# A change to a kernel

A Trainium2 kernel in Tile. Each change is traced through the code before it is run; then its result is given, and at the end why.

## The inputs

From the reference program:

~~~python
D_MODEL = 1024
BATCH = 1
SEQ = 512
DEPTH = 1
GRID_W = 64
CTX_LEN = 256
N_HEADS = 4
D_KEY = D_MODEL // 2
D_VAL = D_MODEL
HEAD_K = D_KEY // N_HEADS
HEAD_V = D_VAL // N_HEADS
DECAY_RANK = 16
DECAY_TAU = 16.0
CHUNK = 64
D_CONV = D_MODEL
CONV_W = 3
D_FF = ((-(-8 * D_MODEL // 3)) + 255) // 256 * 256
EPS = 1e-6
IN_SPLITS = (D_KEY, D_KEY, D_VAL, D_VAL, 2 * DECAY_RANK, D_CONV, D_CONV, D_CONV, D_MODEL, D_MODEL)
N_IN = sum(IN_SPLITS)
kernel_name = "hybrid_gla_shortconv_dit_block"
_drawn_inputs = setup_inputs
def setup_inputs(seed: int = 0) -> dict:
    key = jax.random.key(seed)
    ks = jax.random.split(key, 20)
    nrm = lambda k, shape, s: jax.random.normal(k, shape, jnp.float32) * s
    return {
        "x": nrm(ks[0], (BATCH, SEQ, D_MODEL), 1.0),
        "c": nrm(ks[1], (BATCH, D_MODEL), 1.0),
        "ctx": nrm(ks[2], (BATCH, CTX_LEN, D_MODEL), 1.0),
        "c_ctx": nrm(ks[3], (D_MODEL,), 1.0),
        "w_ada": nrm(ks[4], (DEPTH, D_MODEL, 6 * D_MODEL), 0.5 * D_MODEL ** -0.5),
        "b_ada": nrm(ks[5], (DEPTH, 6 * D_MODEL), 0.01),
        "g_mix": 1.0 + nrm(ks[6], (DEPTH, D_MODEL), 0.02),
        "w_in": nrm(ks[7], (DEPTH, D_MODEL, N_IN), D_MODEL ** -0.5),
        "w_dec_up": nrm(ks[8], (DEPTH, 2, DECAY_RANK, D_KEY), DECAY_RANK ** -0.5),
        "b_dec": nrm(ks[9], (DEPTH, 2, D_KEY), 0.1),
        "g_head": 1.0 + nrm(ks[10], (DEPTH, HEAD_V), 0.02),
        "w_gla_out": nrm(ks[11], (DEPTH, D_VAL, D_MODEL), D_VAL ** -0.5),
        "w_conv": nrm(ks[12], (DEPTH, CONV_W, D_CONV), CONV_W ** -0.5),
        "w_conv_out": nrm(ks[13], (DEPTH, D_CONV, D_MODEL), D_CONV ** -0.5),
        "w_mix_out": nrm(ks[14], (DEPTH, D_MODEL, D_MODEL), D_MODEL ** -0.5),
        "g_ffn": 1.0 + nrm(ks[15], (DEPTH, D_MODEL), 0.02),
        "w_ffn_in": nrm(ks[16], (DEPTH, D_MODEL, 2 * D_FF), D_MODEL ** -0.5),
        "w_ffn_out": nrm(ks[17], (DEPTH, D_FF, D_MODEL), D_FF ** -0.5),
        "g_final": 1.0 + nrm(ks[18], (D_MODEL,), 0.02),
    }
def setup_inputs(seed=0):
    import zlib
    import numpy as np
    out = dict(_drawn_inputs(seed))
    spreads = {}
    factors = {'ctx': 14.554,
     'c_ctx': 22.611,
     'b_ada': 4.45,
     'g_mix': 6.622,
     'w_dec_up': 3.214,
     'b_dec': 64.0,
     'g_head': 176.717,
     'g_ffn': 64.0,
     'g_final': 23.818}
    for name, (base, spread) in spreads.items():
        noise = np.random.default_rng([zlib.crc32(name.encode()), seed]).standard_normal(out[name].shape)
        drawn = base * np.exp(spread * noise) if base else spread * noise
        out[name] = __import__('jax').numpy.asarray(drawn.astype(out[name].dtype))
    for name, factor in factors.items():
        out[name] = (out[name] * factor).astype(out[name].dtype)
    return out
~~~

## The kernel

This version passes the check below. Parts that the changes do not touch are left out, as marked.

~~~python
from contextlib import ExitStack
import concourse.bass as bass
import concourse.tile as tile
from concourse import mybir
from concourse._compat import with_exitstack
from concourse.masks import make_identity
F32 = mybir.dt.float32
F32R = mybir.dt.float32r
BF16 = mybir.dt.bfloat16
U8 = mybir.dt.uint8
AF = mybir.ActivationFunctionType
ALU = mybir.AluOpType
PSUM = bass.MemoryType.PSUM
P = 128
D = 1024
KT = D // P
T = 512
TC = 256
NT = T // P
NC_ = TC // P
H = 4
HV = 256
CH = 64
DFF = 2816
FT = DFF // P
EPS = 1e-6
INV_TAU = 1.0 / 16.0
QSCALE = 128.0 ** -0.5
ORDER0 = "5 B 7 B 9 B 4 B 14 B 1 F0 5 B 1 kt0 1 A 4 F1 kv0 4 kt1 1 A 1 A 2 kv1 3 A 3 o 8 A 13 ot"
ORDER = "10 B 1 B 2 B 6 B 9 B 4 B F0 17 kt0 F1 A 2 kv0 2 kt1 11 kv1 A A 1 A A 2 o 33 ot"
ORDER3 = "3 B 4 B 3 B 12 B 4 B B 9 F1 F0 11 kt0 5 kv0 2 kt1 11 kv1 13 o 10 ot"
CQ, CK, CV, CG, CD = 0, 512, 1024, 2048, 3072
CCB, CCC, CCH, CGA, CGB = 3104, 4128, 5152, 6176, 7200
R_GM, R_GF, R_BA, R_GH, R_BD, R_WC, R_N = 0, 8, 16, 64, 66, 74, 98
@with_exitstack
def hybrid_block(ctx: ExitStack, tc: tile.TileContext, x, c, ctxt, c_ctx, w_ada, b_ada, g_mix, w_in,
# ... lines 37 to 42 left out
    cst = ctx.enter_context(tc.tile_pool(name="cst", bufs=1))
    wp = ctx.enter_context(tc.tile_pool(name="wp", bufs=3))
    up = ctx.enter_context(tc.tile_pool(name="up", bufs=1))
    sm = ctx.enter_context(tc.tile_pool(name="sm", bufs=4))
    ps = ctx.enter_context(tc.tile_pool(name="ps", bufs=8, space=PSUM))
    NU = 10
    NX = 29
    G3 = 4
    def u2(name, dt=F32, shape=(P, 512)):
        return up.tile(list(shape), dt, tag="u2", name=name, bufs=NU)
    def uv(name, dt=F32, shape=(P, 512)):
        return up.tile(list(shape), dt, tag="uv", name=name, bufs=6)
    def hbig(name):
        t = [up.tile([P, 4, T], F32R, tag="hb", name=f"{name}{i}", bufs=4) for i in range(4)]
        return t[:2], t[2:]
    def uh(name, dt=F32, shape=(P, 512)):
        return up.tile(list(shape), dt, tag="uh", name=name, bufs=8)
    def uo(name, dt=F32, shape=(P, 512)):
        return up.tile(list(shape), dt, tag="uo", name=name, bufs=8)
    def ux(name, dt=F32, shape=(P, 512)):
        return ep.tile(list(shape), dt, tag="ux", name=name, bufs=NX)
    def bank(name, shape=(P, 512)):
        return ps.tile(list(shape), F32, tag="ps", name=name, bufs=3)
    def gbank(name, shape=(P, 512)):
        return ps.tile(list(shape), F32, tag="pg", name=name, bufs=5)
    pinned = [False]
    def pin(ins):
        if pinned[0]:
            tc.keep_in_program_order(ins)
    class Pinned:
        def __init__(self, engine):
            self.engine = engine
        def __getattr__(self, op):
            return lambda *a, **k: pin(getattr(self.engine, op)(*a, **k))
    act_, dve = Pinned(nc.scalar), Pinned(nc.vector)
    def f32(ap):
        return ap.bitcast(F32)
    def split(src, hi, lo):
        act_.copy(hi, src)
        dve.tensor_sub(lo, src, f32(hi))
    def raw_unit(src, name):
        a, b = src.shape[0] // P, src.shape[1]
        r = wp.tile([P, a, b], F32, tag="raw", name=f"r_{name}", bufs=4)
        nc.sync.dma_start(r, src.rearrange("(a p) b -> p a b", p=P))
        return r
    def split_raw(r, name):
        shp = list(r.shape)
        hi = wp.tile(shp, F32R, tag="whi", name=f"h_{name}", bufs=4)
        lo = wp.tile(shp, F32R, tag="wlo", name=f"l_{name}", bufs=4)
        split(r, hi, lo)
        return hi, lo
    class Slab:
        def __init__(self, w, c0, n, name, k0=0, k1=KT):
            per = 1024 // n
            self.u = []
            for k in range(k0, k1, per):
                e = min(k + per, k1)
                hl = split_raw(raw_unit(w[k * P:e * P, c0:c0 + n], f"{name}_{k}"), f"{name}_{k}")
                self.u += [(hl, i) for i in range(e - k)]
            self.k0 = k0
        def at(self, k, cs):
            (hi, lo), i = self.u[k - self.k0]
            return hi[:, i, cs], lo[:, i, cs]
    pe_pinned = [False]
    def pe_pin(ins):
        if pinned[0] or pe_pinned[0]:
            tc.keep_in_program_order(ins)
    def mm(*a, **k):
        pe_pin(nc.tensor.matmul(*a, **k))
    def tr(*a):
        pe_pin(nc.tensor.transpose(*a))
    def mm3(o, a, b, start, stop):
        mm(o, a[0], b[0], start=start, stop=False)
        mm(o, a[0], b[1], start=False, stop=False)
        mm(o, a[1], b[0], start=False, stop=stop)
    def rstd_of(ss, n, width, name):
        r = sm.tile([P, n], F32, tag=f"rs{n}", name=f"rs_{name}")
        act_.activation(r, ss, AF.Sqrt, bias=eps, scale=1.0 / width)
        dve.reciprocal(r, r)
        return r
    c_rows = cst.tile([16, P], F32, name="c_rows")
    nc.sync.dma_start(c_rows[0:8, :], c.rearrange("o (r f) -> (o r) f", f=P))
    nc.sync.dma_start(c_rows[8:16, :], c_ctx.rearrange("(r f) -> r f", f=P))
    ident = cst.tile([P, P], F32, name="ident")
    make_identity(nc, ident)
    vrow = u2("vrow")
    vec = cst.tile([P, R_N], F32, name="vec")
    for r0, src in ((R_GM, g_mix), (R_GF, g_ffn), (R_BA, b_ada), (R_GH, g_head)):
        n = src.shape[1] // P
        nc.gpsimd.dma_start(vrow[r0:r0 + n, :P], src.rearrange("o (r f) -> (o r) f", f=P))
    nc.gpsimd.dma_start(vrow[R_BD:R_BD + 8, :P], b_dec[0].rearrange("d (r f) -> (d r) f", f=P))
    nc.gpsimd.dma_start(vrow[R_WC:R_WC + 24, :P], w_conv[0].rearrange("d (r f) -> (d r) f", f=P))
    eps = cst.tile([P, 1], F32, name="eps")
    nc.vector.memset(eps, EPS)
    ones = cst.tile([P, P], F32R, name="ones")
    smask = cst.tile([P, TC + T], BF16, name="smask")
    nc.vector.memset(smask, 1.0)
    nc.vector.memset(smask.rearrange("p (n c) -> p n c", c=CH)[:, :, 0:1], 0.0)
    zeros = cst.tile([P, T], BF16, name="zeros")
    nc.vector.memset(zeros, 0.0)
    masks = []
    for d in range(2):
# ... lines 145 to 152 left out
        mk = cst.tile([P, NT, P], U8, name=f"mask{d}")
        for s_ in range(NT):
            nc.vector.tensor_copy(mk[:, s_, :], m[:, :P])
        masks.append(mk)
    TP = []
    for d in range(2):
        t = cst.tile([P, NT, P], F32, name=f"TP{d}")
        nc.vector.memset(t, 0.0)
        TP.append(t)
    cps = bank("cps")
    nc.tensor.transpose(cps[:, :16], c_rows, ident[:16, :16])
    c2 = cst.tile([P, 16], F32, name="c2")
    silu_c = nc.scalar.activation(c2, cps[:, :16], AF.Silu)
    c2v = c2.rearrange("p (s k) -> p k s", s=2)
    hp = tc.alloc_tile_pool(name="hp", bufs=1)
    cw = hp.tile([P, KT, 32], F32, name="cw")
    nc.vector.memset(cw, 0.0)
    nc.vector.tensor_copy(cw[:, :, 0:2], c2v)
    sel = hp.tile([P, 2], F32, name="sel")
    nc.vector.tensor_add(sel, ident[:, 0:2], ident[:, 32:34])
    nc.vector.tensor_add(sel, sel, ident[:, 64:66])
    nc.vector.tensor_add(sel, sel, ident[:, 96:98])
    xsT = hp.tile([P, KT, T], F32, name="xsT")
    def token_load(i):
        if i < NT:
            xt = hp.tile([P, D], F32, tag="xt", name=f"xt{i}", bufs=4)
            nc.sync.dma_start(xt, x[i * P:(i + 1) * P, :])
        else:
            xt = wp.tile([P, D], F32, tag="raw", name=f"xt{i}", bufs=4)
            nc.sync.dma_start(xt, ctxt[(i - NT) * P:(i - NT + 1) * P, :])
        return xt
    def tokens(i, xt, dst, j):
        junk = u2(f"junk{i}", BF16, (P, D))
        ss = sm.tile([P, 1], F32, tag="ss", name=f"ss{i}")
        nc.scalar.activation(junk, xt, AF.Square, accum_out=ss)
        r = rstd_of(ss, 1, D, f"x{i}")
        nc.vector.tensor_scalar_mul(xt, xt, r)
        for hh_ in range(2):
            tp = gbank(f"xtp{i}_{hh_}", (P, 4, P))
            for k in range(4):
                tr(tp[:, k, :], xt[:, (hh_ * 4 + k) * P:(hh_ * 4 + k + 1) * P], ident)
            if hh_ == 0:
                nc.scalar.copy(dst[0][:, :, j * P:(j + 1) * P], tp)
            else:
                nc.vector.tensor_copy(dst[1][:, :, j * P:(j + 1) * P], tp)
    modT = cst.tile([P, KT, 2, 2], F32, name="modT")
    gs = cst.tile([P, KT, 2], F32, name="gs")
    def ada_load(p_):
        us = []
        for u_ in range(4):
            if u_ % 2 == 0:
                t = wp.tile([P, 2, 2, 256], F32, tag="raw", name=f"wa{p_}{u_}", bufs=4)
            else:
                t = hp.tile([P, 2, 2, 256], F32, tag="wa", name=f"wa{p_}{u_}", bufs=4)
            for a in range(2):
                k = 2 * u_ + a
                nc.sync.dma_start(t[:, a], w_ada[k * P:(k + 1) * P, :2 * D].rearrange("p (s f) -> p s f", s=2)[:, :, p_ * 256:(p_ + 1) * 256])
            us.append(t)
        return us
    def ada_rows(p_, us):
        rows = gbank(f"ada{p_}")
        for k in range(KT):
            g_ = 32 * (k % 4)
            mm(rows[g_:g_ + 32, :], cw[:, k, :], us[k // 2][:, k % 2].rearrange("p s f -> p (s f)"), start=k < 4, stop=k >= 4)
        rsb = u2(f"adar{p_}")
        nc.vector.tensor_copy(rsb, rows)
        return rsb
    hhi, hlo = hbig("h")
    h = [(hhi[k // 4][:, k % 4, :], hlo[k // 4][:, k % 4, :]) for k in range(KT)]
    hc = []
    def mod_split(src, f, j, hi, lo):
        g_, sh = gs[:, f, j:j + 1], modT[:, f, 0, j:j + 1]
        nc.scalar.activation(hi, src, AF.Identity, scale=g_, bias=sh)
        nc.vector.tensor_scalar(src, src, g_, sh, ALU.mult, ALU.add)
        nc.vector.tensor_sub(lo, src, f32(hi))
    def modulate(p_, rsb):
        cp = gbank(f"adac{p_}")
        for f_ in range(2):
            for s_ in range(2):
                o0 = (f_ * 2 + s_) * 2
                mm(cp[:, o0:o0 + 2], rsb[:, s_ * 256 + f_ * P:s_ * 256 + (f_ + 1) * P], sel, start=True, stop=True)
        fs = slice(2 * p_, 2 * p_ + 2)
        ba = vec[:, R_BA:R_BA + 2 * KT].rearrange("p (s f) -> p f s", s=2)
        nc.vector.tensor_tensor(modT[:, fs], cp[:, 0:8].rearrange("p (f s c) -> p f s c", f=2, s=2),
                                ba[:, fs, :].unsqueeze(3).broadcast_to([P, 2, 2, 2]), ALU.add)
        nc.vector.scalar_tensor_tensor(gs[:, fs, :], modT[:, fs, 1, :], 1.0,
                                       vec[:, R_GM + 2 * p_:R_GM + 2 * p_ + 2].unsqueeze(2).broadcast_to([P, 2, 2]), ALU.add, ALU.mult)
        for f in (2 * p_, 2 * p_ + 1):
            mod_split(xsT[:, f, :], f, 0, *h[f])
    def wdu_load():
        wraw = u2("wraw")
        whi_ = u2("wdhi", F32R)
        for d in range(2):
            for r in range(4):
                nc.gpsimd.dma_start(wraw[d * 64 + r * 16:d * 64 + r * 16 + 16, :], w_dec_up[0, d])
        nc.vector.tensor_copy(whi_, wraw)
        for d in range(2):
            a = d * 64
            nc.vector.tensor_copy(wdu[a:a + 32, :], f32(whi_)[a:a + 32, :])
            nc.vector.tensor_sub(wdu[a + 32:a + 64, :], wraw[a + 32:a + 64, :], f32(whi_)[a + 32:a + 64, :])
    wdu = cst.tile([P, 512], F32R, name="wdu")
    ddT = cst.tile([P, TC + T], F32R, name="ddT")
    def proj(slab, j, name, rhs=None, lo=0, n=T, o=None):
        o = bank(name) if o is None else o
        for _ in proj_steps(slab, j, o, rhs, lo, n):
            pass
        return o
    def proj_steps(slab, j, o, rhs=None, lo=0, n=T):
        rhs = rhs or h
        for k in range(KT):
            if k:
                yield
            mm3(o[:, lo:lo + n], slab.at(k, slice(j * P, (j + 1) * P)),
                (rhs[k][0][:, lo:lo + n], rhs[k][1][:, lo:lo + n]), k == 0, k == KT - 1)
    def run(steps):
        for _ in steps:
            pass
    pr = [dict(v=[None] * (NC_ + NT)) for _ in range(H)]
    stv = [u2(f"st{i}", F32, (P, 4, P)) for i in range(2)]
    def v_load(hd, q):
        return raw_unit(w_in[q * 512:(q + 1) * 512, CV + hd * HV:CV + (hd + 1) * HV], f"v{hd}_{q}")
    def v_split(hd, q, r):
        hi, lo = split_raw(r, f"v{hd}_{q}")
        pr[hd].setdefault("vw", []).extend((hi[:, i, :], lo[:, i, :]) for i in range(4))
    def kq_load(hd, q):
        t = wp.tile([P, 4, 256], F32, tag="raw", name=f"r_kq{hd}_{q}", bufs=4)
        nc.sync.dma_start(t[:, :, 0:P], w_in[q * 512:(q + 1) * 512, CK + hd * P:CK + (hd + 1) * P].rearrange("(a p) b -> p a b", p=P))
        nc.sync.dma_start(t[:, :, P:], w_in[q * 512:(q + 1) * 512, CQ + hd * P:CQ + (hd + 1) * P].rearrange("(a p) b -> p a b", p=P))
        return t
    def slab_split(store, key, q, r, name):
        if key not in store:
            store[key] = Slab.__new__(Slab)
            store[key].u, store[key].k0 = [], 0
        hl = split_raw(r, name)
        store[key].u += [(hl, i) for i in range(4)]
    def kq_split(hd, q, r):
        slab_split(pr[hd], "kq", q, r, f"kq{hd}_{q}")
    def v_tile(hd, i):
        units = pr[hd]["vw"]
        o = bank(f"v{hd}_{i}")
        for k in range(KT):
            yield
            a = hc[k] if i < NC_ else h[k]
            j = (i if i < NC_ else i - NC_) * P
            mm3(o[:, :HV], (a[0][:, j:j + P], a[1][:, j:j + P]), units[k], k == 0, k == KT - 1)
        v_done(hd, i, o)
    def v_done(hd, i, o):
        if i % 2 == 0:
            pr[hd]["vt", i // 2] = uv(f"v{hd}_{i // 2}", F32R, (P, 2, HV)), u2(f"vl{hd}_{i // 2}", F32R, (P, 2, HV))
        t = tuple(w_[:, i % 2, :] for w_ in pr[hd]["vt", i // 2])
        split(o[:, :HV], *t)
        pr[hd]["v"][i] = t
        if hd == 0:
            st = stv[i // 4][:, i % 4, :].rearrange("p (d m l r) -> p d m l r", d=2, m=2, l=2)
            ddr = o[:, HV:HV + 32].rearrange("p (d r) -> p d r", d=2)
            ddh = sm.tile([P, 2, 16], F32R, tag="ddh", name=f"ddh{i}", bufs=2)
            dve.tensor_copy(ddh, ddr)
            for m in range(2):
                dve.tensor_copy(st[:, :, m, 0, :], f32(ddh))
                dve.tensor_sub(st[:, :, m, 1, :], ddr, f32(ddh))
    def k_tile(hd, ctx_):
        if "kT" not in pr[hd]:
            pr[hd]["kT"] = gp.tile([P, TC + T], F32, tag="kT", name=f"kT{hd}", bufs=2)
        kT = pr[hd]["kT"]
        if ctx_:
            o = bank(f"kc{hd}")
            yield
            yield from proj_steps(pr[hd]["kq"], 0, o, hc, 0, TC)
            act_.copy(kT[:, :TC], o[:, :TC])
        else:
            o = bank(f"kl{hd}")
            yield
            yield from proj_steps(pr[hd]["kq"], 0, o)
            act_.copy(kT[:, TC:], o)
    def q_tile(hd):
        o = bank(f"q{hd}")
        yield
        yield from proj_steps(pr[hd]["kq"], 1, o)
        pr[hd]["qT"] = gp.tile([P, T], F32, tag="qT", name=f"qT{hd}", bufs=2)
        dve.tensor_scalar_mul(pr[hd]["qT"], o, QSCALE)
    def ddt(i):
        tp = gbank(f"ddt{i}")
        tr(tp[:, :P], stv[i // 4][:, i % 4, :], ident)
        nc.vector.tensor_copy(ddT[:, i * P:(i + 1) * P], tp[:, :P])
    NW = HV + 32
    def w0_load(p_):
        r = hp.tile([P, 2, NW + 256], F32, tag="wr", name=f"r_w0{p_}", bufs=2)
        for d0, c0, n in ((0, CV, HV), (HV, CD, 32), (NW, CK, P), (NW + P, CQ, P)):
            nc.sync.dma_start(r[:, :, d0:d0 + n], w_in[p_ * 256:(p_ + 1) * 256, c0:c0 + n].rearrange("(a p) b -> p a b", p=P))
        return r
    def w0_at(k, a, e):
        return tuple(w_[:, k % 2, a:e] for w_ in w0[k // 2])
    def gather_v(os, src, k):
        for i, o in enumerate(os):
            mm3(o[:, :NW], tuple(w_[:, i * P:(i + 1) * P] for w_ in src[k]), w0_at(k, 0, NW), k == 0, k == KT - 1)
    def gather(o, c0, src, k, n=T):
        mm3(o[:, :n], w0_at(k, c0, c0 + P), tuple(w_[:, :n] for w_ in src[k]), k == 0, k == KT - 1)
    w0 = []
    xts = [token_load(i) for i in range(NT)]
    was = {0: ada_load(0)}
    wr = w0_load(0)
    was[1] = ada_load(1)
    lat = (xsT[:, :4, :], xsT[:, 4:, :])
    vps = bank("vps")
    pe_pinned[0] = True
    for i in range(NT):
        tokens(i, xts[i], lat, i)
    tr(vps[:, :R_N], vrow[:R_N, :P], ident[:R_N, :R_N])
    nc.vector.tensor_copy(vec, vps[:, :R_N])
    rsb = ada_rows(0, was[0])
    modulate(0, rsb)
    w0.append(split_raw(wr, "w00"))
    vo = [(bank if i < 3 else gbank)(f"v0_{NC_ + i}") for i in range(NT)]
    ko, qo = gbank("kl0"), gbank("q0")
    wdu_load()
    def mod_ctx(f):
        t = uh(f"hc{f}", F32R, (P, 2, TC))
        mod_split(xcT[f // 4][:, f % 4, :], f, 1, t[:, 0, :], t[:, 1, :])
        hc.append((t[:, 0, :], t[:, 1, :]))
    for p_ in range(4):
        k = 2 * p_
        if p_ < 3:
            wr = w0_load(p_ + 1)
        if p_ < 2:
            was[p_ + 2] = ada_load(p_ + 2)
        if p_ == 3:
            xts = [token_load(NT + i) for i in range(NC_)]
            xcT = [wp.tile([P, 4, TC], F32, tag="raw", name=f"xcT{i}", bufs=4) for i in range(2)]
        gather_v(vo, h, k)
        gather(ko, NW, h, k)
        gather(qo, NW + P, h, k)
        if p_ < 3:
            rsb = ada_rows(p_ + 1, was[p_ + 1])
        else:
            for i in range(NC_):
                tokens(NT + i, xts[i], xcT, i)
            for f in range(KT):
                mod_ctx(f)
        gather_v(vo, h, k + 1)
        if p_ < 3:
            modulate(p_ + 1, rsb)
            w0.append(split_raw(wr, f"w0{p_ + 1}"))
        gather(ko, NW, h, k + 1)
        gather(qo, NW + P, h, k + 1)
    hp.release()
    gp = tc.alloc_tile_pool(name="gp", bufs=1)
    og = []
    vc = [gbank(f"v0_{i}") for i in range(NC_)]
    for k in range(3):
        gather_v(vc, hc, k)
    v_done(0, NC_, vo[0])
    kc = bank("kc0")
    kT0 = pr[0]["kT"] = gp.tile([P, TC + T], F32, tag="kT", name="kT0", bufs=2)
    nc.scalar.copy(kT0[:, TC:], ko)
    pr[0]["qT"] = gp.tile([P, T], F32, tag="qT", name="qT0", bufs=2)
    nc.vector.tensor_scalar_mul(pr[0]["qT"], qo, QSCALE)
    for i in range(1, NT):
        v_done(0, NC_ + i, vo[i])
    for k in range(3, KT + 3):
        if k < KT:
            gather_v(vc, hc, k)
        gather(kc, NW, hc, k - 3, TC)
    for i in range(NC_):
        v_done(0, i, vc[i])
    nc.scalar.copy(kT0[:, :TC], kc[:, :TC])
    for i in range(NC_, NC_ + NT):
        ddt(i)
    def g3(name, bufs):
        return gp.tile([P, TC + T], F32, tag="g3", name=name, bufs=bufs)
    NCH, NLC, NS = (TC + T) // CH, T // CH, (TC + T) // P
    orders = [list(range(NS)), [1, 0] + list(range(NS - 1, NC_ - 1, -1))]
    def decays(hd):
        t1s, las, bs = [], [], []
        for d in range(2):
            bd = vec[:, R_BD + d * H + hd:R_BD + d * H + hd + 1]
            t1, la = g3(f"t1_{hd}{d}", G3), g3(f"la_{hd}{d}", G3)
            for (o0, n_) in ((0, TC), (TC, T)):
                z = gbank(f"z{hd}{d}{o0}")
                mm(z[:, :n_], wdu[d * 64:(d + 1) * 64, hd * P:(hd + 1) * P], ddT[d * 64:(d + 1) * 64, o0:o0 + n_],
                                 start=True, stop=True)
                act_.activation(t1[:, o0:o0 + n_], z[:, :n_], AF.Abs, bias=bd)
                dve.tensor_scalar(la[:, o0:o0 + n_], z[:, :n_], bd, 0.0, ALU.add, ALU.min)
            t1s.append(t1)
            las.append(la)
            yield
        for d in range(2):
            act_.activation(t1s[d], t1s[d], AF.Exp, scale=-1.0)
        yield
        for d in range(2):
            act_.activation(t1s[d], t1s[d], AF.Ln, bias=1.0)
            dve.tensor_sub(las[d], t1s[d], las[d])
            b = g3(f"b_{hd}{d}", G3)
            if d == 0:
                dve.tensor_tensor_scan(b, smask, las[d], 0.0, ALU.mult, ALU.add)
            else:
                dve.tensor_tensor_scan(b[:, ::-1], smask, las[d][:, ::-1], 0.0, ALU.mult, ALU.add)
            bs.append(b)
            if d == 0:
                yield
        pr[hd]["b"] = bs
    def scaled(hd):
        kT, qT = pr[hd]["kT"], pr[hd]["qT"]
        pr[hd].update(parts=[], k2s=[None, None], q2s=[None, None], decs=[None, None], kts=[None, None], states=[{}, {}])
        def first(d):
            bc = pr[hd]["b"][d].rearrange("p (n c) -> p n c", c=CH)
            mid, last = (CH // 2 - 1, CH - 1) if d == 0 else (CH // 2, 0)
            lat = bc[:, TC // CH:, :]
            X1 = gp.tile([P, NLC, CH], F32, tag="g2", name=f"X1_{hd}{d}", bufs=6)
            dve.tensor_tensor(X1, lat, lat[:, :, mid:mid + 1].broadcast_to([P, NLC, CH]), ALU.subtract)
            k2 = g3(f"k2_{hd}{d}", G3)
            dve.tensor_tensor(k2.rearrange("p (n c) -> p n c", c=CH), bc, bc[:, :, last:last + 1].broadcast_to([P, NCH, CH]), ALU.subtract)
            return bc[:, :, last], X1.rearrange("p n c -> p (n c)"), k2
        def exps1(d, X1):
            q1 = gp.tile([P, T], F32, tag="g2", name=f"q1_{hd}{d}", bufs=6)
            k1 = gp.tile([P, T], F32, tag="g2", name=f"k1_{hd}{d}", bufs=6)
            act_.activation(q1, X1, AF.Exp, scale=-INV_TAU)
            act_.activation(k1, X1, AF.Exp, scale=INV_TAU)
            return q1, k1
        def exps2(d, ends, k2):
            q2 = gp.tile([P, T], F32, tag="g2", name=f"q2_{hd}{d}", bufs=6)
            act_.activation(q2, pr[hd]["b"][d][:, TC:], AF.Exp, scale=-INV_TAU)
            act_.activation(k2, k2, AF.Exp, scale=INV_TAU)
            ed = sm.tile([P, NCH], F32, tag="ed", name=f"ed{hd}{d}")
            act_.activation(ed, ends, AF.Exp, scale=-INV_TAU)
            return q2, ed
        e0, X0, k20 = first(0)
        q10, k10 = exps1(0, X0)
        yield
        e1, X1, k21 = first(1)
        q20, ed0 = exps2(0, e0, k20)
        yield
        dve.tensor_mul(q10, q10, qT)
        dve.tensor_mul(k10, k10, kT[:, TC:])
        q11, k11 = exps1(1, X1)
        yield
        dve.tensor_mul(q20, q20, qT)
        dve.tensor_mul(k20, k20, kT)
        pr[hd]["parts"].append((q10, k10, q20, k20, ed0, 0, 1))
        q21, ed1 = exps2(1, e1, k21)
        yield
        dve.tensor_mul(q11, q11, qT)
        dve.tensor_mul(k11, k11, kT[:, TC:])
        yield
        dve.tensor_mul(q21, q21, qT)
        dve.tensor_mul(k21, k21, kT)
        pr[hd]["parts"].append((q11, k11, q21, k21, ed1, 1, 0))
    def scores(hd, d):
        q1, k1, q2, k2, ed, first_half, second_half = pr[hd]["parts"][d]
        F = gbank(f"F{hd}{d}", (P, NT, P))
        mm(F.rearrange("p s c -> p (s c)"), zeros[:, :P], zeros, start=True, stop=True)
        HC = CH // 2
# ... lines 504 to 521 left out
        dec = sm.tile([P, NS], F32, tag="dec", name=f"dec{hd}{d}")
# ... lines 523 to 526 left out
    def keys(hd, d):
        kt = gp.tile([P, NS - 1, P], F32R, tag="kt", name=f"kt{hd}{d}", bufs=2)
        parts = []
        for a, e in ((0, 2), (2, NS - 1)):
            tp = gbank(f"kt{hd}{d}{a}", (P, 4, P))
            for i in range(a, e):
                s_ = orders[d][i]
                tr(tp[:, i - a, :], pr[hd]["k2s"][d][:, s_ * P:(s_ + 1) * P], ident)
            kl = u2(f"ktl{hd}{d}{a}", F32R, (P, e - a, P))
            split(tp[:, :e - a, :], kt[:, a:e, :], kl)
            parts += [(kt[:, a + i, :], kl[:, i, :]) for i in range(e - a)]
        pr[hd]["kts"][d] = parts
    def recur(hd, d):
        v, kts, decs, states = (pr[hd][n] for n in ("v", "kts", "decs", "states"))
        S = None
        if d == 1:
            pf = gp.tile([P, T], F32, tag="g2", name=f"pf{hd}", bufs=6)
            dve.tensor_add(pf, TP[0].rearrange("p s c -> p (s c)"), TP[1].rearrange("p s c -> p (s c)"))
            pr[hd]["pf"] = [gp.tile([P, T], F32R, tag="g2", name=f"pf{i}{hd}", bufs=6) for i in "hl"]
            split(pf, *pr[hd]["pf"])
        kv = [gbank(f"kv{hd}{d}{i}", (P, 2, HV)) for i in range(3)]
        for i, s_ in enumerate(orders[d][:-1]):
            mm3(kv[i // 2][:, i % 2, :], kts[d][i], v[s_], True, True)
        for i, s_ in enumerate(orders[d][:-1]):
            Sn = gp.tile([P, HV], F32, tag="S", name=f"S{hd}{d}{s_}", bufs=9)
            if S is None:
                dve.tensor_copy(Sn, kv[i // 2][:, i % 2, :])
            else:
                dve.scalar_tensor_tensor(Sn, S, decs[d][:, s_:s_ + 1], kv[i // 2][:, i % 2, :], ALU.mult, ALU.add)
            S = Sn
            states[d][orders[d][i + 1]] = S
    def outputs(hd):
        v, q2s, states = (pr[hd][n] for n in ("v", "q2s", "states"))
        pf = pr[hd]["pf"]
        ss = sm.tile([P, NT], F32, tag="sso", name=f"sso{hd}")
        ops = []
        for s_ in range(NT):
            sl = slice(s_ * P, (s_ + 1) * P)
            if s_ % 2 == 0:
                ob = gbank(f"o{hd}{s_}", (P, 2, HV))
            o = ob[:, s_ % 2, :]
            mm3(o, tuple(w_[:, sl] for w_ in pf), v[NC_ + s_], True, False)
            for d in range(2):
                mm(o, q2s[d][:, sl], states[d][NC_ + s_], start=False, stop=d == 1)
            ops.append(o)
        for s_ in range(NT):
            junk = gp.tile([P, HV], F32, tag="junk", name=f"ju{hd}{s_}")
            act_.activation(junk, ops[s_], AF.Square, accum_out=ss[:, s_:s_ + 1])
        pr[hd]["o"] = ops, rstd_of(ss, NT, HV, f"o{hd}")
    def turned(hd):
        ops, r = pr[hd]["o"]
        ot = [gbank(f"ot{hd}{j}") for j in range(2)]
        for s_ in range(NT):
            on = gp.tile([P, HV], F32, tag="on", name=f"on{hd}{s_}", bufs=2)
            act_.mul(on, ops[s_], r[:, s_:s_ + 1])
            for j in range(2):
                tr(ot[j][:, s_ * P:(s_ + 1) * P], on[:, j * P:(j + 1) * P], ident)
        for j in range(2):
            t = uo(f"og{hd}{j}")
            dve.tensor_scalar_mul(t, ot[j], vec[:, R_GH + j:R_GH + j + 1])
            og.append(t)
        gate()
    mg = [None] * KT
    slabs = {}
    def g_tile(hd, j):
        o = bank(f"g{hd}_{j}")
        yield
        yield from proj_steps(slabs["g", hd], j, o)
        t = gp.tile([P, T], F32, tag="sg", name=f"sg{hd}_{j}", bufs=3)
        act_.activation(t, o, AF.Silu)
        gate_open[2 * hd + j] = t
        gate()
    gate_open = {}
    def gate():
        for i in sorted(gate_open):
            if i < len(og):
                dve.tensor_mul(og[i], og[i], gate_open.pop(i))
    def gb_tile(p_, j):
        o = bank(f"gb{p_}{j}")
        yield
        yield from proj_steps(slabs["gb", p_], j, o)
        mg[2 * p_ + j] = uh(f"m{p_}{j}")
        act_.activation(mg[2 * p_ + j], o, AF.Sigmoid)
    G_ORDER = [("g", 1), ("g", 2), ("gb", 0), ("gb", 1), ("gb", 2), ("g", 3), ("gb", 3)]
    queue = [("g", 0, q) for q in range(2)] + [(a, n_, q) for n_ in range(1, H) for a in ("v", "kq") for q in range(2)] + [(a, n_, q) for a, n_ in G_ORDER for q in range(2)]
    loaded = []
    def load_unit():
        if len(loaded) < len(queue):
            a, n_, q = queue[len(loaded)]
            if a == "v":
                r = v_load(n_, q)
            elif a == "kq":
                r = kq_load(n_, q)
            else:
                c0 = (CG if a == "g" else CGB) + n_ * 256
                r = raw_unit(w_in[q * 512:(q + 1) * 512, c0:c0 + 256], f"{a}{n_}_{q}")
            loaded.append(r)
    splits = [0]
    def split_unit():
        i = splits[0]
        splits[0] += 1
        a, n_, q = queue[i]
        if a == "v":
            v_split(n_, q, loaded[i])
        elif a == "kq":
            kq_split(n_, q, loaded[i])
        else:
            slab_split(slabs, (a, n_), q, loaded[i], f"{a}{n_}_{q}")
        load_unit()
    def fills(hd):
        if hd < 0:
            for j in range(2):
                yield from g_tile(0, j)
        elif hd + 1 < H:
            n_ = hd + 1
            for i in range(NC_ + NT):
                yield from v_tile(n_, i)
            for t in (k_tile(n_, True), k_tile(n_, False), q_tile(n_)):
                yield from t
        else:
            for a, p_ in G_ORDER:
                for j in range(2):
                    yield from (g_tile if a == "g" else gb_tile)(p_, j)
    for _ in range(4):
        load_unit()
    stages = {hd: dict(A=decays(hd), B=scaled(hd)) for hd in range(H)}
    pinned[0] = True
    split_unit()
    split_unit()
    SPLITS0 = (3, 7)
    SPLITS = (3, 34, 60, 61)
    SPLITS3 = (8, 15, 24, 29, 42, 46, 48, 58, 71, 76, 79, 96)
    work, nwork = fills(-1), 0
    def fill(n, hd):
        nonlocal nwork
        for _ in range(n):
            if nwork in (SPLITS0 if hd < 0 else SPLITS if hd + 1 < H else SPLITS3):
                split_unit()
            next(work, None)
            nwork += 1
    fill(4, -1)
    for i in range(NC_):
        ddt(i)
    for _ in range(2):
        next(stages[0]["A"])
# ... lines 672 to 675 left out
    for hd in range(H):
        work, nwork = fills(hd), 0
        for p_ in ((ORDER0 if hd == 0 else ORDER) if hd + 1 < H else ORDER3).split():
            if p_ == "A":
                if hd + 1 < H:
                    next(stages[hd + 1]["A"], None)
            elif p_ == "B":
                next(stages[hd]["B"], None)
            elif p_ in ("ot", "o"):
                (turned if p_ == "ot" else outputs)(hd)
            elif p_[0] in "Fk":
                dict(F=scores, kt=keys, kv=recur)[p_[:-1]](hd, int(p_[-1]))
            else:
                fill(int(p_), hd)
        if hd + 1 < H:
            run(stages[hd + 1]["A"])
            fill(73 - nwork, hd)
    fill(113 - nwork, H - 1)
    pinned[0] = False
    gp.release()
    ep = ctx.enter_context(tc.tile_pool(name="ep", bufs=1))
    mod2 = cst.tile([P, KT], F32, name="mod2")
# ... lines 698 to 700 left out
    def ada_tick():
        for m, q, acc in ada_open:
            o = gbank(f"ad{m}{q}")
            if m != 3:
                for i in range(2):
# ... lines 706 to 737 left out
    ROWS, GW = T // CH, 64
    cu = []
    for pr in range(KT // 2):
# ... lines 741 to 772 left out
    def branch_gate(pr):
        sl_ = Slab(w_in, CGA + pr * 256, 256, f"ga{pr}")
        for j in range(2):
            o = proj(sl_, j, f"ga{pr}{j}")
            sas[pr, j] = ux(f"sa{pr}{j}")
            nc.scalar.activation(sas[pr, j], o, AF.Sigmoid)
    branch_gate(0)
    for pr in range(KT // 2):
# ... lines 781 to 788 left out
        hi, lo = mk(f"ogh{i}", F32R), mk(f"ogl{i}", F32R)
# ... lines 790 to 792 left out
    for pr in range(KT // 2):
# ... lines 794 to 812 left out
        xt = [uo(f"x1_{t}{i}") for i in range(2)]
# ... lines 814 to 816 left out
    sso = cst.tile([P, NT, 2], F32, name="ssm")
# ... lines 818 to 820 left out
    def scale2(t):
        ss = sm.tile([P, 1], F32, tag="ss", name=f"s2_{t}")
        dve.tensor_add(ss, sso[:, t, 0:1], sso[:, t, 1:2])
        r = rstd_of(ss, 1, D, f"f{t}")
        return lambda: gained2(t, r)
    def gained2(t, r):
        for q in range(2):
            xgs[t, q] = u2(f"xg{t}{q}")
            dve.scalar_tensor_tensor(xgs[t, q], x1[t][q], r, gates[4][q], ALU.mult, ALU.mult)
    tps = {}
    def turn2(t):
        for q in range(2):
            tp = tps[t, q] = (gbank if t < 2 else bank)(f"x1t{t}{q}", (P, 4, P))
            for k in range(4):
                tr(tp[:, k, :], xgs[t, q][:, k * P:(k + 1) * P], ident)
    def add2(t, q):
        tmp = tps[t, q, 0] = u2(f"h2t{t}{q}", F32, (P, 4, P))
        dve.tensor_tensor(tmp, tps[t, q], mod2[:, 4 * q:4 * q + 4].unsqueeze(2).broadcast_to([P, 4, P]), ALU.add)
    def split2(t, q):
        split(tps[t, q, 0], h2h[q][:, :, t * P:(t + 1) * P], h2l[q][:, :, t * P:(t + 1) * P])
    def shift2(t):
        for q in range(2):
            tmp = tps[t, q, 0] = u2(f"h2t{t}{q}", F32, (P, 4, P))
            for k in range(4):
                act_.activation(tmp[:, k, :], tps[t, q][:, k, :], AF.Identity, bias=mod2[:, 4 * q + k:4 * q + k + 1])
            split2(t, q)
    def residual(t, ch, o):
        tmp = u2(f"mt{ch}{t}")
        dve.tensor_mul(tmp, o, gates[2][ch])
        dve.tensor_add(x1[t][ch], x1[t][ch], tmp)
        act_.activation(tmp, x1[t][ch], AF.Square, accum_out=sso[:, t, ch:ch + 1])
    def mix(t, ch, sl_, after=None):
        o = bank(f"mx{ch}{t}")
        for k in range(KT):
            mm3(o, tuple(a[:, t * P:(t + 1) * P] for a in me[k]), sl_.at(k, slice(0, 512)), k == 0, k == KT - 1)
            if after and k in after:
                after[k]()
        return o
# ... lines 859 to 868 left out
    def ff_split(a, q):
        slab_split(ff0, a, q, raws[a, q], f"{a}0_{q * 4}")
# ... lines 871 to 873 left out
        def a1():
            add2(1, 0)
            ff_split("fa", 0)
            split2(1, 0)
        def a3():
            add2(1, 1)
            ff_split("fa", 1)
            split2(1, 1)
        def a5():
            gains[2]()
            ff_split("fb", 0)
        return {1: a1, 3: a3, 5: a5}
    pinned[0] = True
# ... lines 887 to 900 left out
    for pr in range(FT // 2):
# ... lines 902 to 927 left out
    sso = cst.tile([P, NT, 3], F32, name="ssf")
    KL = 14
    for ch in range(2):
# ... lines 931 to 936 left out
        for k, t, (o, a, e, _) in steps:
            mm3(o[:, :e - a], tuple(w_[:, t * P:(t + 1) * P] for w_ in act[k]), sl_.at(k, slice(a, e)), k == 0, k == FT - 1)
        for t in range(NT):
# ... lines 940 to 947 left out
            else:
                ss = sm.tile([P, 1], F32, tag="ss", name=f"sf{t}")
# ... lines 950 to 957 left out
_INS = ["x", "c", "ctx", "c_ctx", "w_ada", "b_ada", "g_mix", "w_in", "w_dec_up", "b_dec", "g_head", "w_gla_out",
        "w_conv", "w_conv_out", "w_mix_out", "g_ffn", "w_ffn_in", "w_ffn_out", "g_final"]
_OUTS = [((1, 512, 1024), "float32")]
def kernel(**inputs):
# ... lines 962 to 968 left out
    for name in _INS:
        a = _np.ascontiguousarray(inputs[name])
        arrays[f"in_{name}_dram"] = a
        args.append(nc.dram_tensor(f"in_{name}_dram", a.shape, _mybir.dt.from_np(a.dtype), kind="ExternalInput").ap())
    for i, (shape, dtype) in enumerate(_OUTS):
        dt = _mybir.dt.from_np(_np.dtype(dtype))
        args.append(nc.dram_tensor(f"out_{i}_dram", shape, dt, kind="ExternalOutput").ap())
# ... lines 976 to 980 left out
~~~

## The check

Each version is built for the chip and then run in the instruction-level simulator with its race detector on. The run must end, and the outputs must be finite and agree with the reference within bounds. A version can fail by a data race, a semaphore race, a deadlock, NaN or inf, wrong values, a read of memory that it has not written, or a refusal by the build. The simulator fills memory that was never written with NaN and refuses most reads of bytes that still belong to an earlier tile. Tile gives a tile its slot at its first write; tiles of one tag take their slots in the order in which the code first writes them, while other ready work may be reordered; a deadlock over slots is found when the kernel is built. The race detector takes semaphore waits and drains, with what follows from them, as order. Queue order serves between TensorE's matmuls and transposes, except in the row-tile case below; on another engine it does not order a compute instruction's write after an earlier compute instruction's read, whatever the distance. It also counts as data races, when nothing orders them, two engines on one PSUM bank and 32-partition quadrant, reads included; two matmuls from different row tiles of one tiling mode into one bank and quadrant; and two Pool instructions in which different Q7 cores both read or both write the same 16 partitions, the cores being counted from each operand's start partition. A wait on an engine's compute instruction covers its earlier compute instructions. Most reads of SBUF or PSUM bytes last written under another tensor's name are refused, padding included.

## Change 1, to the kernel above

~~~diff
--- before.py
+++ after.py
@@ -26,7 +26,7 @@
 EPS = 1e-6
 INV_TAU = 1.0 / 16.0
 QSCALE = 128.0 ** -0.5
-ORDER0 = "5 B 7 B 9 B 4 B 14 B 1 F0 5 B 1 kt0 1 A 4 F1 kv0 4 kt1 1 A 1 A 2 kv1 3 A 3 o 8 A 13 ot"
+ORDER0 = "17 B 3 B 4 B 6 B 9 B 1 F0 5 B 1 kt0 1 A 4 F1 kv0 4 kt1 1 A 1 A 2 kv1 3 A 3 o 8 A 13 ot"
 ORDER = "10 B 1 B 2 B 6 B 9 B 4 B F0 17 kt0 F1 A 2 kv0 2 kt1 11 kv1 A A 1 A A 2 o 33 ot"
 ORDER3 = "3 B 4 B 3 B 12 B 4 B B 9 F1 F0 11 kt0 5 kv0 2 kt1 11 kv1 13 o 10 ot"
 CQ, CK, CV, CG, CD = 0, 512, 1024, 2048, 3072
@@ -103,9 +103,8 @@
         def at(self, k, cs):
             (hi, lo), i = self.u[k - self.k0]
             return hi[:, i, cs], lo[:, i, cs]
-    pe_pinned = [False]
     def pe_pin(ins):
-        if pinned[0] or pe_pinned[0]:
+        if pinned[0]:
             tc.keep_in_program_order(ins)
     def mm(*a, **k):
         pe_pin(nc.tensor.matmul(*a, **k))
@@ -162,7 +161,9 @@
     cps = bank("cps")
     nc.tensor.transpose(cps[:, :16], c_rows, ident[:16, :16])
     c2 = cst.tile([P, 16], F32, name="c2")
-    silu_c = nc.scalar.activation(c2, cps[:, :16], AF.Silu)
+    nc.scalar.activation(c2, cps[:, :16], AF.Silu)
+    root = sm.tile([P, 1], F32, tag="ss", name="root")
+    nc.scalar.activation(root, c2[:, 0:1], AF.Sqrt, bias=eps, scale=0.0)
     c2v = c2.rearrange("p (s k) -> p k s", s=2)
     hp = tc.alloc_tile_pool(name="hp", bufs=1)
     cw = hp.tile([P, KT, 32], F32, name="cw")
@@ -181,20 +182,17 @@
             xt = wp.tile([P, D], F32, tag="raw", name=f"xt{i}", bufs=4)
             nc.sync.dma_start(xt, ctxt[(i - NT) * P:(i - NT + 1) * P, :])
         return xt
-    def tokens(i, xt, dst, j):
+    def normed(i, xt):
         junk = u2(f"junk{i}", BF16, (P, D))
         ss = sm.tile([P, 1], F32, tag="ss", name=f"ss{i}")
-        nc.scalar.activation(junk, xt, AF.Square, accum_out=ss)
-        r = rstd_of(ss, 1, D, f"x{i}")
-        nc.vector.tensor_scalar_mul(xt, xt, r)
+        act_.activation(junk, xt, AF.Square, accum_out=ss)
+        dve.tensor_scalar_mul(xt, xt, rstd_of(ss, 1, D, f"x{i}"))
+    def turn(i, xt, dst, j):
         for hh_ in range(2):
             tp = gbank(f"xtp{i}_{hh_}", (P, 4, P))
             for k in range(4):
                 tr(tp[:, k, :], xt[:, (hh_ * 4 + k) * P:(hh_ * 4 + k + 1) * P], ident)
-            if hh_ == 0:
-                nc.scalar.copy(dst[0][:, :, j * P:(j + 1) * P], tp)
-            else:
-                nc.vector.tensor_copy(dst[1][:, :, j * P:(j + 1) * P], tp)
+            (act_.copy if hh_ == 0 else dve.tensor_copy)(dst[hh_][:, :, j * P:(j + 1) * P], tp)
     modT = cst.tile([P, KT, 2, 2], F32, name="modT")
     gs = cst.tile([P, KT, 2], F32, name="gs")
     def ada_load(p_):
@@ -215,16 +213,16 @@
             g_ = 32 * (k % 4)
             mm(rows[g_:g_ + 32, :], cw[:, k, :], us[k // 2][:, k % 2].rearrange("p s f -> p (s f)"), start=k < 4, stop=k >= 4)
         rsb = u2(f"adar{p_}")
-        nc.vector.tensor_copy(rsb, rows)
+        dve.tensor_copy(rsb, rows)
         return rsb
     hhi, hlo = hbig("h")
     h = [(hhi[k // 4][:, k % 4, :], hlo[k // 4][:, k % 4, :]) for k in range(KT)]
     hc = []
     def mod_split(src, f, j, hi, lo):
         g_, sh = gs[:, f, j:j + 1], modT[:, f, 0, j:j + 1]
-        nc.scalar.activation(hi, src, AF.Identity, scale=g_, bias=sh)
-        nc.vector.tensor_scalar(src, src, g_, sh, ALU.mult, ALU.add)
-        nc.vector.tensor_sub(lo, src, f32(hi))
+        act_.activation(hi, src, AF.Identity, scale=g_, bias=sh)
+        dve.tensor_scalar(src, src, g_, sh, ALU.mult, ALU.add)
+        dve.tensor_sub(lo, src, f32(hi))
     def modulate(p_, rsb):
         cp = gbank(f"adac{p_}")
         for f_ in range(2):
@@ -233,23 +231,26 @@
                 mm(cp[:, o0:o0 + 2], rsb[:, s_ * 256 + f_ * P:s_ * 256 + (f_ + 1) * P], sel, start=True, stop=True)
         fs = slice(2 * p_, 2 * p_ + 2)
         ba = vec[:, R_BA:R_BA + 2 * KT].rearrange("p (s f) -> p f s", s=2)
-        nc.vector.tensor_tensor(modT[:, fs], cp[:, 0:8].rearrange("p (f s c) -> p f s c", f=2, s=2),
-                                ba[:, fs, :].unsqueeze(3).broadcast_to([P, 2, 2, 2]), ALU.add)
-        nc.vector.scalar_tensor_tensor(gs[:, fs, :], modT[:, fs, 1, :], 1.0,
-                                       vec[:, R_GM + 2 * p_:R_GM + 2 * p_ + 2].unsqueeze(2).broadcast_to([P, 2, 2]), ALU.add, ALU.mult)
-        for f in (2 * p_, 2 * p_ + 1):
-            mod_split(xsT[:, f, :], f, 0, *h[f])
+        dve.tensor_tensor(modT[:, fs], cp[:, 0:8].rearrange("p (f s c) -> p f s c", f=2, s=2),
+                          ba[:, fs, :].unsqueeze(3).broadcast_to([P, 2, 2, 2]), ALU.add)
+        dve.scalar_tensor_tensor(gs[:, fs, :], modT[:, fs, 1, :], 1.0,
+                                 vec[:, R_GM + 2 * p_:R_GM + 2 * p_ + 2].unsqueeze(2).broadcast_to([P, 2, 2]), ALU.add, ALU.mult)
+        mod_split(xsT[:, 2 * p_, :], 2 * p_, 0, *h[2 * p_])
+        w0.append(split_raw(wrs[p_], f"w0{p_}"))
+        mod_split(xsT[:, 2 * p_ + 1, :], 2 * p_ + 1, 0, *h[2 * p_ + 1])
     def wdu_load():
         wraw = u2("wraw")
         whi_ = u2("wdhi", F32R)
         for d in range(2):
             for r in range(4):
                 nc.gpsimd.dma_start(wraw[d * 64 + r * 16:d * 64 + r * 16 + 16, :], w_dec_up[0, d])
-        nc.vector.tensor_copy(whi_, wraw)
+        return wraw, whi_
+    def wdu_split(wraw, whi_):
+        dve.tensor_copy(whi_, wraw)
         for d in range(2):
             a = d * 64
-            nc.vector.tensor_copy(wdu[a:a + 32, :], f32(whi_)[a:a + 32, :])
-            nc.vector.tensor_sub(wdu[a + 32:a + 64, :], wraw[a + 32:a + 64, :], f32(whi_)[a + 32:a + 64, :])
+            dve.tensor_copy(wdu[a:a + 32, :], f32(whi_)[a:a + 32, :])
+            dve.tensor_sub(wdu[a + 32:a + 64, :], wraw[a + 32:a + 64, :], f32(whi_)[a + 32:a + 64, :])
     wdu = cst.tile([P, 512], F32R, name="wdu")
     ddT = cst.tile([P, TC + T], F32R, name="ddT")
     def proj(slab, j, name, rhs=None, lo=0, n=T, o=None):
@@ -306,10 +307,10 @@
             st = stv[i // 4][:, i % 4, :].rearrange("p (d m l r) -> p d m l r", d=2, m=2, l=2)
             ddr = o[:, HV:HV + 32].rearrange("p (d r) -> p d r", d=2)
             ddh = sm.tile([P, 2, 16], F32R, tag="ddh", name=f"ddh{i}", bufs=2)
-            dve.tensor_copy(ddh, ddr)
-            for m in range(2):
-                dve.tensor_copy(st[:, :, m, 0, :], f32(ddh))
-                dve.tensor_sub(st[:, :, m, 1, :], ddr, f32(ddh))
+            act_.copy(ddh, ddr)
+            act_.copy(st[:, :, :, 0, :], f32(ddh).unsqueeze(2).broadcast_to([P, 2, 2, 16]))
+            dve.tensor_tensor(st[:, :, :, 1, :], ddr.unsqueeze(2).broadcast_to([P, 2, 2, 16]),
+                              f32(ddh).unsqueeze(2).broadcast_to([P, 2, 2, 16]), ALU.subtract)
     def k_tile(hd, ctx_):
         if "kT" not in pr[hd]:
             pr[hd]["kT"] = gp.tile([P, TC + T], F32, tag="kT", name=f"kT{hd}", bufs=2)
@@ -333,7 +334,7 @@
     def ddt(i):
         tp = gbank(f"ddt{i}")
         tr(tp[:, :P], stv[i // 4][:, i % 4, :], ident)
-        nc.vector.tensor_copy(ddT[:, i * P:(i + 1) * P], tp[:, :P])
+        dve.tensor_copy(ddT[:, i * P:(i + 1) * P], tp[:, :P])
     NW = HV + 32
     def w0_load(p_):
         r = hp.tile([P, 2, NW + 256], F32, tag="wr", name=f"r_w0{p_}", bufs=2)
@@ -348,75 +349,95 @@
     def gather(o, c0, src, k, n=T):
         mm3(o[:, :n], w0_at(k, c0, c0 + P), tuple(w_[:, :n] for w_ in src[k]), k == 0, k == KT - 1)
     w0 = []
+    def warm(n):
+        for _ in range(n):
+            mm(vo[0], zeros[:, :P], zeros, start=True, stop=True)
+    vo = [bank(f"v0_{NC_}")]
+    was = {0: ada_load(0)}
     xts = [token_load(i) for i in range(NT)]
-    was = {0: ada_load(0)}
-    wr = w0_load(0)
+    wrs = [w0_load(0)]
     was[1] = ada_load(1)
+    wdu_ = wdu_load()
     lat = (xsT[:, :4, :], xsT[:, 4:, :])
+    pinned[0] = True
+    warm(24)
+    rsb = ada_rows(0, was[0])
+    normed(0, xts[0])
     vps = bank("vps")
-    pe_pinned[0] = True
+    tr(vps[:, :R_N], vrow[:R_N, :P], ident[:R_N, :R_N])
+    dve.tensor_copy(vec, vps[:, :R_N])
     for i in range(NT):
-        tokens(i, xts[i], lat, i)
-    tr(vps[:, :R_N], vrow[:R_N, :P], ident[:R_N, :R_N])
-    nc.vector.tensor_copy(vec, vps[:, :R_N])
-    rsb = ada_rows(0, was[0])
+        if i + 1 < NT:
+            normed(i + 1, xts[i + 1])
+        warm(4)
+        turn(i, xts[i], lat, i)
     modulate(0, rsb)
-    w0.append(split_raw(wr, "w00"))
-    vo = [(bank if i < 3 else gbank)(f"v0_{NC_ + i}") for i in range(NT)]
+    wdu_split(*wdu_)
+    warm(6)
+    vo += [(bank if i < 3 else gbank)(f"v0_{NC_ + i}") for i in range(1, NT)]
     ko, qo = gbank("kl0"), gbank("q0")
-    wdu_load()
     def mod_ctx(f):
         t = uh(f"hc{f}", F32R, (P, 2, TC))
         mod_split(xcT[f // 4][:, f % 4, :], f, 1, t[:, 0, :], t[:, 1, :])
         hc.append((t[:, 0, :], t[:, 1, :]))
+    def gather_kq(k):
+        gather(ko, NW, h, k)
+        gather(qo, NW + P, h, k)
     for p_ in range(4):
         k = 2 * p_
         if p_ < 3:
-            wr = w0_load(p_ + 1)
+            wrs.append(w0_load(p_ + 1))
         if p_ < 2:
             was[p_ + 2] = ada_load(p_ + 2)
-        if p_ == 3:
+        if p_ == 2:
             xts = [token_load(NT + i) for i in range(NC_)]
+        gather_v(vo, h, k)
+        if p_ == 0:
+            gather_kq(k)
+            gather_v(vo, h, k + 1)
+            gather_kq(k + 1)
+            rsb = ada_rows(1, was[1])
+            modulate(1, rsb)
+        elif p_ < 3:
+            rsb = ada_rows(p_ + 1, was[p_ + 1])
+            gather_kq(k)
+            modulate(p_ + 1, rsb)
+            if p_ == 2:
+                for i in range(NC_):
+                    normed(NT + i, xts[i])
+            gather_v(vo, h, k + 1)
+            gather_kq(k + 1)
+        else:
             xcT = [wp.tile([P, 4, TC], F32, tag="raw", name=f"xcT{i}", bufs=4) for i in range(2)]
-        gather_v(vo, h, k)
-        gather(ko, NW, h, k)
-        gather(qo, NW + P, h, k)
-        if p_ < 3:
-            rsb = ada_rows(p_ + 1, was[p_ + 1])
-        else:
             for i in range(NC_):
-                tokens(NT + i, xts[i], xcT, i)
-            for f in range(KT):
+                turn(NT + i, xts[i], xcT, i)
+            for f in range(4):
                 mod_ctx(f)
-        gather_v(vo, h, k + 1)
-        if p_ < 3:
-            modulate(p_ + 1, rsb)
-            w0.append(split_raw(wr, f"w0{p_ + 1}"))
-        gather(ko, NW, h, k + 1)
-        gather(qo, NW + P, h, k + 1)
+            gather_kq(k)
+            gather_v(vo, h, k + 1)
+            gather_kq(k + 1)
+    for f in range(4, KT):
+        mod_ctx(f)
     hp.release()
     gp = tc.alloc_tile_pool(name="gp", bufs=1)
     og = []
+    kT0 = pr[0]["kT"] = gp.tile([P, TC + T], F32, tag="kT", name="kT0", bufs=2)
+    act_.copy(kT0[:, TC:], ko)
+    pr[0]["qT"] = gp.tile([P, T], F32, tag="qT", name="qT0", bufs=2)
+    dve.tensor_scalar_mul(pr[0]["qT"], qo, QSCALE)
     vc = [gbank(f"v0_{i}") for i in range(NC_)]
-    for k in range(3):
-        gather_v(vc, hc, k)
-    v_done(0, NC_, vo[0])
-    kc = bank("kc0")
-    kT0 = pr[0]["kT"] = gp.tile([P, TC + T], F32, tag="kT", name="kT0", bufs=2)
-    nc.scalar.copy(kT0[:, TC:], ko)
-    pr[0]["qT"] = gp.tile([P, T], F32, tag="qT", name="qT0", bufs=2)
-    nc.vector.tensor_scalar_mul(pr[0]["qT"], qo, QSCALE)
-    for i in range(1, NT):
+    kc = gbank("kc0")
+    for i in range(NT):
         v_done(0, NC_ + i, vo[i])
-    for k in range(3, KT + 3):
+    for k in range(KT + 2):
         if k < KT:
             gather_v(vc, hc, k)
-        gather(kc, NW, hc, k - 3, TC)
-    for i in range(NC_):
-        v_done(0, i, vc[i])
-    nc.scalar.copy(kT0[:, :TC], kc[:, :TC])
-    for i in range(NC_, NC_ + NT):
-        ddt(i)
+        if k >= 2:
+            gather(kc, NW, hc, k - 2, TC)
+    def head0_ctx():
+        for i in range(NC_):
+            v_done(0, i, vc[i])
+        act_.copy(kT0[:, :TC], kc[:, :TC])
     def g3(name, bufs):
         return gp.tile([P, TC + T], F32, tag="g3", name=name, bufs=bufs)
     NCH, NLC, NS = (TC + T) // CH, T // CH, (TC + T) // P
@@ -585,7 +606,6 @@
             t = uo(f"og{hd}{j}")
             dve.tensor_scalar_mul(t, ot[j], vec[:, R_GH + j:R_GH + j + 1])
             og.append(t)
-        gate()
     mg = [None] * KT
     slabs = {}
     def g_tile(hd, j):
@@ -593,14 +613,17 @@
         yield
         yield from proj_steps(slabs["g", hd], j, o)
         t = gp.tile([P, T], F32, tag="sg", name=f"sg{hd}_{j}", bufs=3)
+        if hd == 0:
+            dve.tensor_copy(t, o)
+            g_open.append((j, t))
+            return
+        for i, t_ in g_open:
+            act_.activation(t_, t_, AF.Silu)
+            dve.tensor_mul(og[i], og[i], t_)
+        g_open.clear()
         act_.activation(t, o, AF.Silu)
-        gate_open[2 * hd + j] = t
-        gate()
-    gate_open = {}
-    def gate():
-        for i in sorted(gate_open):
-            if i < len(og):
-                dve.tensor_mul(og[i], og[i], gate_open.pop(i))
+        dve.tensor_mul(og[2 * hd + j], og[2 * hd + j], t)
+    g_open = []
     def gb_tile(p_, j):
         o = bank(f"gb{p_}{j}")
         yield
@@ -650,17 +673,20 @@
     for _ in range(4):
         load_unit()
     stages = {hd: dict(A=decays(hd), B=scaled(hd)) for hd in range(H)}
-    pinned[0] = True
     split_unit()
+    head0_ctx()
     split_unit()
+    for i in range(NC_, NC_ + NT):
+        ddt(i)
     SPLITS0 = (3, 7)
     SPLITS = (3, 34, 60, 61)
+    SPLITS1 = (25, 34, 60, 61)
     SPLITS3 = (8, 15, 24, 29, 42, 46, 48, 58, 71, 76, 79, 96)
     work, nwork = fills(-1), 0
     def fill(n, hd):
         nonlocal nwork
         for _ in range(n):
-            if nwork in (SPLITS0 if hd < 0 else SPLITS if hd + 1 < H else SPLITS3):
+            if nwork in (SPLITS0 if hd < 0 else SPLITS1 if hd == 0 else SPLITS if hd + 1 < H else SPLITS3):
                 split_unit()
             next(work, None)
             nwork += 1
~~~

### Trace

1. Hunks in order.
 - `ORDER0`: fills before the first five `B`s change.
 - `pe_pinned` goes; `pinned[0]` is set earlier.
 - `silu_c` is unnamed; `root` is added (tag `ss`).
 - `tokens` becomes `normed` and `turn`, on `act_`/`dve`.
 - `ada_rows`, `mod_split`, `modulate` are pinned; `modulate` now also splits `wrs[p_]`.
 - `wdu_load` is separated from `wdu_split`.
 - `v_done`: ScalarE copies and one broadcast subtract.
 - `ddt` is pinned.
 - Prologue: `warm` into `vo[0]`, loads and gathers reordered, `kc` in tag `pg`, `head0_ctx` moved.
 - `gate` is replaced by `g_open` (tag `sg`).
 - `ddt(2..5)` moves after the second `split_unit`; `SPLITS1` is added.

2. ORDER0. The fills before F0 were 5+7+9+4+14+1=40; now 17+3+4+6+9+1=40. Five `B`s precede F0 in both. `parts[0]` is appended in the fourth advance of `scaled` and `parts[1]` in the sixth, which sits before `F1`. Every use follows its producer.

3. Can `root` produce NaN? `eps` is memset earlier and c2 is finite, so Sqrt(0·c2+1e-6) is finite. It takes one of four `ss` slots and has no later reader, so it frees at once. No printed line reads `silu_c`; whether a left-out line does cannot be settled here.

4. PSUM tag `ps`, three slots. First writes are `cps`, `vo[0]` (first warm matmul), `vps`; then `vo[1]` and `vo[2]`. They need `cps` (freed by the Silu) and `vps` (freed by `dve.tensor_copy(vec, ...)`), both earlier in program order. Warm operands are the memset bf16 `zeros`; the output is 512 fp32, one bank. The real group opens with `k == 0` as start on columns 0:288. By the Trainium skill's PSUM page, that clears the written bits and overwrites, so zeros from warming cannot matter; they would be zeros in any case. Columns 288 and up are never read.

5. Tag `pg`, five slots. Prologue: `ada0`, the xtp pairs and `adac0` free through their copies. Then `vo[3]`, `ko`, `qo` hold three, leaving two for ada/adac or one xtp pair. At the end `vc[0]` and `vc[1]` make five, and `kc` is a sixth. Does it block? `kc` is first written at k=2, after `act_.copy(kT0[:, TC:], ko)` and the qT multiply in program order. Those need finished gathers and other work that is earlier in program order, so ko's slot frees and no cycle forms.

6. Tag `raw`, four slots.
 - was[0] and was[1] hold two each.
 - was[2] (p_=0) needs `ada_rows(0)`, done before the loop.
 - was[3] (p_=1) needs `ada_rows(1)`, in p_=0.
 - The context tokens (p_=2) need `ada_rows(2)`, in p_=1.
 - `xcT` (first written p_=3) needs `ada_rows(3)`, in p_=2.
 - The four `load_unit` calls need `turn` and `mod_ctx`, all earlier.

 Tag `wa` follows the same chain. Tag `wr` has two slots: load 2 at p_=1 needs `wrs[0]` split in `modulate(0)`; load 3 at p_=2 needs `wrs[1]` split in `modulate(1)`. Both precede.

7. Does `w0[p_]` exist when gathered? `modulate(0)` appends index 0 before the loop. In p_=0, `wrs` has two entries before `modulate(1)`; at p_=2 it has four before `modulate(3)`. Each append precedes its gathers. `modulate(0)` reads vec, copied before the turns, and xsT, filled by four turns.

8. Tags `whi`/`wlo`, four slots, all held by w0. The first split unit waits for `w0[0]`, last read by kc's gathers of k=0,1. Those PE instructions come earlier, and their inputs depend on no split unit. The second needs `w0[1]`, likewise. No wait runs backward.

9. Context. `mod_ctx` 0..3 runs in p_=3 and 4..7 after the loop; `hc` has eight entries in f order before `gather_v(vc, hc, 0)`. Tag `uh` has eight slots. `hp.release()` follows every use of xsT, wr, wa and xt. `kT0`, in `gp`, is written after those uses in program order.

10. `v_done`. `ddr` is [P,2,16] in PSUM; `unsqueeze(2)` with broadcast gives [P,2,2,16]. `st[:, :, :, 0, :]` has strides d 64, m 32, r 1: three free dims, as `modT`'s add has. The subtract takes one PSUM input and one SBUF input, as the PSUM page demands. Per m it is ddr minus ddh, the same values. Is the bank read by ScalarE and VectorE together? Both are accesses of one tile, which Tile serializes by bank. Each quarter of stv that `ddt(i)` reads has its 2·2·2·16 = 128 columns written.

11. ddT order: `head0_ctx` makes i=0,1 before `ddt(0..1)`; i=2..5 are done before their transposes. All six precede `stages[0]["A"]`. The wdu DMAs fill 128 rows of wraw before `wdu_split`, which precedes `decays`.

12. u2, ten slots: vrow, the two mask tiles `m`, wraw, whi_, one or two adar, one junk, then stv (2) and vl (3). The first group is freed before the second needs its space. No overflow.

13. `g_tile`. Suspicion: `og[2 * hd + j]` is now indexed at once, so does it exist? For head 3, each tile takes eight yields; tile m ends when nwork is 8(m+1). Tiles g3 are numbers 10 and 11, ending at 88 and 96. ORDER3's fills before `ot` are 3+4+3+12+4+9+11+5+2+11+13+10=87, so `ot` runs with nwork=87, and tile 10 ends in the final fill. og then has eight entries. Heads 1 and 2 were turned earlier, and g_open's og[0], og[1] come from head 0. Closed with a margin of two advances.

14. Tag `sg`, three slots: two are held from head 0. At `g_tile(1,0)` the loop issues their Silu and multiply before the new `t`, which has a free slot anyway. The held copies are written by `dve.tensor_copy` from the finished PSUM group.

15. SPLITS1: unit 4 (kq1 q0) moves from 3 to 25, unit 5 stays at 34. v tiles occupy 6·8=48 advances, so `k_tile(1)` reads kq after both. Units 6 and 7 at 60 and 61 reuse v1's slots, done by 48. The total stays four for head 0, keeping the queue in step.

16. Left out in part: scores, ada_tick, steps_of and the tail; these are not judged. Printed slot chains all point to earlier instructions, and new operands are legal and written before reading. The riskiest new access is `og[2 * hd + j]` for head 3, closed by ORDER3's 87 against tile 10's 88. The forecast is a pass; the remaining doubt is slots in unseen lines.

Verdict before the run: it passes the check (chance of passing: 82 in 100).

### Result

The version passed the check. It also gave the right result on a Trainium2 chip.

## Why change 1 passed

A near version deadlocked:

~~~text
DeadlockException: Deadlock detected!
Tile r_w03_526 (needed by I-527, InstDMACopy from kernel.py::342) is waiting for a slot of tag 'wr' of pool 'hp' (bufs=2); all of that tag's slots are held by r_w01_360, r_w02_445.
Tile warm_424 (needed by I-425, InstMatmult from kernel.py::110) is waiting for a slot of tag 'ps' of pool 'ps' (bufs=3); all of that tag's slots are held by v0_2_354, v0_3_355, v0_4_356.
Tile xt4_531 (needed by I-532, InstDMACopy from kernel.py::183) is waiting for a slot of tag 'raw' of pool 'wp' (bufs=4); all of that tag's slots are held by wa20_365, wa22_371, wa30_450, wa32_456.
[cut]
~~~

From that version to this one:

~~~diff
--- before.py
+++ after.py
@@ -164,5 +164,5 @@
     nc.scalar.activation(c2, cps[:, :16], AF.Silu)
     root = sm.tile([P, 1], F32, tag="ss", name="root")
-    nc.scalar.activation(root, eps, AF.Sqrt)
+    nc.scalar.activation(root, c2[:, 0:1], AF.Sqrt, bias=eps, scale=0.0)
     c2v = c2.rearrange("p (s k) -> p k s", s=2)
     hp = tc.alloc_tile_pool(name="hp", bufs=1)
@@ -351,7 +351,7 @@
     w0 = []
     def warm(n):
-        o = bank("warm")
         for _ in range(n):
-            mm(o, zeros[:, :P], zeros, start=True, stop=True)
+            mm(vo[0], zeros[:, :P], zeros, start=True, stop=True)
+    vo = [bank(f"v0_{NC_}")]
     was = {0: ada_load(0)}
     xts = [token_load(i) for i in range(NT)]
@@ -372,8 +372,8 @@
         warm(4)
         turn(i, xts[i], lat, i)
+    modulate(0, rsb)
     wdu_split(*wdu_)
-    modulate(0, rsb)
     warm(6)
-    vo = [(bank if i < 3 else gbank)(f"v0_{NC_ + i}") for i in range(NT)]
+    vo += [(bank if i < 3 else gbank)(f"v0_{NC_ + i}") for i in range(1, NT)]
     ko, qo = gbank("kl0"), gbank("q0")
     def mod_ctx(f):
@@ -398,5 +398,4 @@
             gather_kq(k + 1)
             rsb = ada_rows(1, was[1])
-            warm(3)
             modulate(1, rsb)
         elif p_ < 3:
~~~

The easiest break was a slot cycle in PSUM tag `ps`, which has `bufs=3`. `vo[0]`, `vo[1]` and `vo[2]` hold all three slots from the first gathers until `v_done`, after the projection loop. TensorE is pinned, so any matmul needing a fourth `ps` slot inside the loop stops every later matmul.

The near version did that. `warm` took its own `bank("warm")`, and `warm(3)` stood between `ada_rows(1, was[1])` and `modulate(1, rsb)`. The message shows it: `warm_424` waits for `ps`, held by `v0_2_354`, `v0_3_355` and `v0_4_356`, the three `vo` tiles. The other two waits follow. `r_w01_360` is not split until `modulate(1, rsb)`, so `r_w03_526` has no `wr` slot. `ada_rows(2)` and `ada_rows(3)` never run, so `xt4_531` finds `raw` full of `wa` tiles.

Here `warm` writes `vo[0]`, whose slot is needed anyway, and no `warm` follows the loop's first gather. That second point also protects values. By the PSUM page, a `start=True` matmul inside the open group would overwrite `vo[0]`'s partial sum. Removing `warm(3)` therefore matters beyond slots (keeping it on `vo[0]`: not run). The slot rule comes from the message and `bufs=3`.

The trace in hindsight. The forecast was right. Step 4 decided it: three `ps` slots, with warming placed in `vo[0]` and `cps` and `vps` freed before `vo[1]` and `vo[2]`. Step 6 closed the `raw` and `wr` chains that the near message shows stuck.

Step 4 left unsaid that `warm(6)`, the last call, precedes the first gather, which its overwrite argument needs. Step 16 ranked `og[2 * hd + j]` above the `ps` slots, where the near version broke.

The pass settles step 3's doubt over a reader of `silu_c` and step 16's over slots in left-out lines. The stated chip run also gave the right result.

To carry over. When filler matmuls are added to a pinned TensorE stream, count the PSUM slots held by open accumulation groups at every call. If the filler shares a group's bank, check that its last call precedes the group's first matmul.
